# A change to a kernel

A Trainium2 kernel in Tile. Each change is traced through the code before it is run; then its result is given, and at the end why.

## The inputs

From the reference program:

~~~python
D_MODEL = 1024
BATCH = 1
SEQ = 1024
DEPTH = 1
EPS = 1e-6
A_HEAD_DIM = 64
A_HEADS_PER_GROUP = 4
A_GROUPS = ((128, 1), (512, 4), (2048, 16))
A_HEADS = A_HEADS_PER_GROUP * len(A_GROUPS)
A_WIDTH = A_HEADS * A_HEAD_DIM
A_OUT = A_HEADS_PER_GROUP * A_HEAD_DIM
A_ROT_DIM = A_HEAD_DIM // 4
A_ROPE_THETA = 500000.0
B_HEADS = 8
B_NOPE = 64
B_ROPE = 32
B_QK = B_NOPE + B_ROPE
B_V = 64
B_Q_RANK = 512
B_KV_RANK = 256
B_ROPE_THETA = 10000.0
B_BLOCK = 128
B_OUT = B_HEADS * B_V
D_FF = 4 * D_MODEL
IN_A = 3 * A_WIDTH
IN_B = B_Q_RANK + B_KV_RANK + B_ROPE
IN_G = 2 * D_MODEL
IN_TOTAL = IN_A + IN_B + IN_G
kernel_name = "hybrid_dilated_swa_mla_block"
_drawn_inputs = setup_inputs
def setup_inputs(seed: int = 0) -> dict:
    key = jax.random.key(seed)
    ks = jax.random.split(key, 18)
    f = jnp.float32
    def w(k, shape):
        return jax.random.normal(k, shape, f) * (shape[0] ** -0.5)
    def gain(k, n):
        return 1.0 + 0.05 * jax.random.normal(k, (n,), f)
    return {
        "x": jax.random.normal(ks[0], (BATCH, SEQ, D_MODEL), f),
        "norm_mix_pre": gain(ks[1], D_MODEL),
        "w_in": w(ks[2], (D_MODEL, IN_TOTAL)),
        "b_gate": 0.02 * jax.random.normal(ks[3], (IN_G,), f),
        "mla_q_norm": gain(ks[4], B_Q_RANK),
        "mla_w_uq": w(ks[5], (B_Q_RANK, B_HEADS * B_QK)),
        "mla_kv_norm": gain(ks[6], B_KV_RANK),
        "mla_w_ukv": w(ks[7], (B_KV_RANK, B_HEADS * (B_NOPE + B_V))),
        "w_o_a": w(ks[8], (A_OUT, D_MODEL)),
        "w_o_b": w(ks[9], (B_OUT, D_MODEL)),
        "w_out": w(ks[10], (D_MODEL, D_MODEL)),
        "norm_mix_post": gain(ks[11], D_MODEL),
        "norm_mlp_pre": gain(ks[12], D_MODEL),
        "w_ff1": w(ks[13], (D_MODEL, D_FF)),
        "w_ff2": w(ks[14], (D_FF, D_MODEL)),
        "norm_mlp_post": gain(ks[15], D_MODEL),
    }
def setup_inputs(seed=0):
    import zlib
    import numpy as np
    out = dict(_drawn_inputs(seed))
    spreads = {}
    factors = {'b_gate': 8.0}
    for name, (base, spread) in spreads.items():
        noise = np.random.default_rng([zlib.crc32(name.encode()), seed]).standard_normal(out[name].shape)
        drawn = base * np.exp(spread * noise) if base else spread * noise
        out[name] = __import__('jax').numpy.asarray(drawn.astype(out[name].dtype))
    for name, factor in factors.items():
        out[name] = (out[name] * factor).astype(out[name].dtype)
    return out
~~~

## The kernel

This version passes the check below. Parts that the changes do not touch are left out, as marked.

~~~python
from contextlib import ExitStack
import numpy as np
import concourse.bass as bass
import concourse.tile as tile
from concourse import mybir
from concourse.masks import make_identity
from concourse._compat import with_exitstack
F32 = mybir.dt.float32
F32R = mybir.dt.float32r
AF = mybir.ActivationFunctionType
ALU = mybir.AluOpType
AX = mybir.AxisListType
P = 128
S = 1024
D = 1024
KT = D // P
TT = S // P
EPS = 1e-6
BIG = 3.0e38
NEG = -1.0e30
HA = 64
NJ = 4
NQK = 384
QR, KVR, ROPE = 512, 256, 32
BH, BQK, BV = 8, 96, 64
A_SCALE = HA ** -0.5
B_SCALE = BQK ** -0.5
DFF = 4096
def f32(ap):
    return ap.bitcast(F32)
class Filler:
    def __init__(self, gen):
        self.gen, self.credit = gen, 0.0
    def run(self, ns):
        self.credit += ns
        while self.credit > 0 and self.gen is not None:
            try:
                self.credit -= next(self.gen)
            except StopIteration:
                self.gen = None
    def unit(self):
        while self.gen is not None:
            try:
                if next(self.gen) == 0:
                    break
            except StopIteration:
                self.gen = None
        self.credit = 0.0
@with_exitstack
def tile_hybrid_block(ctx: ExitStack, tc: tile.TileContext, a: dict):
    nc = tc.nc
    V, C, G, PE, SP = nc.vector, nc.scalar, nc.gpsimd, nc.tensor, nc.sync
    def pool(stack, name, side="left", **kw):
        return stack.enter_context(tc.tile_pool(name=name, bufs=1, side=side, reuse_waits="tile", **kw))
    def psum_pool(stack, name):
        return stack.enter_context(tc.tile_pool(name=name, bufs=1, space=bass.MemoryType.PSUM, reuse_waits="tile"))
    ctx.enter_context(tc.manual_schedule())
    const = pool(ctx, "const")
    dram = ctx.enter_context(tc.tile_pool(name="dram", bufs=1, space=bass.MemoryType.DRAM))
    zg = [dram.tile([P, S], F32, name=f"zg{i}") for i in range(2 * KT)]
    hd = [dram.tile([P, D], F32, name=f"hd{i}") for i in range(TT)]
    ud = [dram.tile([P, S], F32, name=f"ud{i}") for i in range(DFF // P)]
    st_ps = ExitStack()
    ps = [psum_pool(st_ps, "psA")]
    def wide(name, tag="w", bufs=1):
        return ps[0].tile([P, 1024], F32, tag=tag, name=name, bufs=bufs)
    nbank = [3]
    def bank(name, tag="n", bufs=None):
        return ps[0].tile([P, 512], F32, tag=tag, name=name, bufs=bufs or nbank[0])
    def split(hi, lo, src, sub=None):
        C.copy(hi, src)
        (sub or V).tensor_sub(lo, src, f32(hi))
    def mm3(out, lhs, rhs, first, last):
        (lh, ll), (rh, rl) = lhs, rhs
        PE.matmul(out, lh, rh, start=first, stop=False)
        PE.matmul(out, lh, rl, start=False, stop=False)
        PE.matmul(out, ll, rh, start=False, stop=last)
    gpre = const.tile([P, KT], F32, name="gpre")
    SP.dma_start(gpre, a["g_pre"])
    ident = const.tile([P, P], F32, name="ident")
    make_identity(nc, ident)
    mhalf = const.tile([P, TT], F32, name="mhalf")
    G.memset(mhalf, -0.5)
    bgate = const.tile([P, 2 * KT], F32, name="bgate")
    r = const.tile([P, TT], F32, name="r")
    rr = const.tile([P, TT], F32, name="rr")
    r1 = const.tile([P, TT], F32, name="r1")
    r2 = const.tile([P, TT], F32, name="r2")
    def rsqrt(out, v):
        G.tensor_tensor(out, v, mhalf[:, :v.shape[1]], op=ALU.pow)
    st_oA, st_oB = ExitStack(), ExitStack()
    oA_pool = pool(st_oA, "oA", "right")
    oA = oA_pool.tile([P, 2, S], F32, name="oA")
    rbc = oA_pool.tile([P, S], F32, name="rbc")
    st_xT = ExitStack()
    xT_pool = pool(st_xT, "xT", "right")
    xh = [xT_pool.tile([P, S], F32R, name=f"xh{k}") for k in range(KT)]
    xl = [xT_pool.tile([P, S], F32R, name=f"xl{k}") for k in range(KT)]
    st_w = ExitStack()
    pw = pool(st_w, "pw")
    def fetch(src, rp=pw, bufs=3):
        raw = rp.tile([P, 1024], F32, tag="raw", name="raw", bufs=bufs)
        m = src.shape[-1]
        SP.dma_start(raw[:, :m], src)
        return raw[:, :m]
    def parts(raw, tag="W", size=768, bufs=8, sub=G):
        m = raw.shape[-1]
        hi = pw.tile([P, size], F32R, tag=tag, name=f"{tag}h", bufs=bufs)
        lo = pw.tile([P, size], F32R, tag=tag, name=f"{tag}l", bufs=bufs)
        split(hi[:, :m], lo[:, :m], raw, sub)
        return hi, lo
    def parts_g(raw, sub=G):
        return parts(raw, "wg", 1024, 4, sub)
    class Weight:
        def __init__(self, src, step):
            n = src.shape[-1]
            self.step, self.per = step, (768 // step) * step
            self.src = [src[:, c:min(c + self.per, n)] for c in range(0, n, self.per)]
            self.raw, self.chunks = [], []
        def fetch(self, n=1, **kw):
            for _ in range(n):
                if len(self.raw) < len(self.src):
                    self.raw.append(fetch(self.src[len(self.raw)], **kw))
        def split(self, n=1, sub=G):
            for _ in range(n):
                if len(self.chunks) < len(self.src):
                    if len(self.raw) == len(self.chunks):
                        self.fetch()
                    self.chunks.append(parts(self.raw[len(self.chunks)], sub=sub))
        def __call__(self, i, w=None, o=0):
            c, j = divmod(i * self.step, self.per)
            return tuple(t[:, j + o:j + o + (w or self.step)] for t in self.chunks[c])
    st0 = ExitStack()
    p0 = pool(st0, "p0")
    ss = const.tile([P, TT], F32, name="ss")
# ... lines 136 to 142 left out
    xrow = [fetch(a["x"][t * P:(t + 1) * P, :], p0, 20) for t in range(TT)]
    SP.dma_start(bgate, a["b_gate"])
    for k in range(KT):
        if k % 2 == 0:
            w0.split()
        C.activation(xh[k], xraw[k], AF.Copy, scale=gpre[:, k:k + 1])
# ... lines 149 to 160 left out
        C.activation(xrow[t], xrow[t], AF.Square, accum_out=ss[:, s1])
# ... lines 162 to 167 left out
    ca = pa.tile([P, TT, 16], F32, name="ca")
    sa = pa.tile([P, TT, 16], F32, name="sa")
    madd = pa.tile([P, 256], F32, name="madd")
    m01 = pa.tile([P, 512], F32, name="m01")
    padd = pa.tile([P, P], F32, name="padd")
    p01 = pa.tile([P, P], F32, name="p01")
    SP.dma_start(ca, a["cos_a"])
    SP.dma_start(sa, a["sin_a"])
    SP.dma_start(madd, a["band_add"])
    SP.dma_start(m01, a["band_01"])
    SP.dma_start(padd, a["par_add"])
    SP.dma_start(p01, a["par_01"])
    def tokens(ap, g, b):
        if g == 0:
            return ap[:, b * P:(b + 1) * P]
        d = 4 if g == 1 else 8
        v = ap.rearrange("p (i d) -> p d i", d=d)
        if g == 1:
            return v[:, b // 2, (b % 2) * P:(b % 2 + 1) * P]
        return v[:, b, :]
    QT = pa.tile([HA + 1, 3, S], F32, name="QT")
    KTt = pa.tile([HA + 1, 3, S], F32, name="KTt")
    def rope_a(t, pp):
        tk = pa.tile([P, NQK], F32, tag="tok", name="tok", bufs=3)
        C.activation(tk, pp[:, :NQK], AF.Copy, scale=r[:, t:t + 1])
        v = tk.rearrange("p (h d) -> p h d", d=HA)
        t1 = pa.tile([P, 6, 16], F32, tag="rt", name="rt1", bufs=2)
        t2 = pa.tile([P, 6, 16], F32, tag="rt2", name="rt2", bufs=2)
        bc = lambda x: x.unsqueeze(1).to_broadcast([P, 6, x.shape[-1]])
        V.tensor_mul(t1, v[:, :, 0:16], bc(ca[:, t, :]))
        V.tensor_mul(t2[:, :, 0:8], v[:, :, 8:16], bc(sa[:, t, 0:8]))
        V.tensor_mul(t2[:, :, 8:16], v[:, :, 0:8], bc(sa[:, t, 8:16]))
        V.tensor_add(v[:, :, 0:16], t1, t2)
        return tk
    def turn_a(t, tk):
        tok = slice(t * P, (t + 1) * P)
        pt = bank("ps_qkT")
        for i in range(3):
            PE.transpose(pt[:, i * P:(i + 1) * P], tk[:, i * P:(i + 1) * P], ident)
        pv = pt[:, :3 * P].rearrange("p (h t) -> p h t", h=3)
        C.copy(QT[0:HA, :, tok], pv[0:HA])
        V.tensor_copy(KTt[0:HA, :, tok], pv[HA:P])
    chores = []
# ... lines 211 to 225 left out
    def proj_v(g, w, after=None):
        for b in range(TT):
            if b % 2 == 0:
                vtile = pa.tile([P, 2, 384], F32, tag="v", name=f"v_{g}_{b}", bufs=12)
# ... lines 230 to 241 left out
    def gate_steps():
# ... lines 243 to 246 left out
        for n in range(2 * KT):
# ... lines 248 to 253 left out
            for hf in range(2):
# ... lines 255 to 266 left out
                z = zp[0].tile([P, 512], F32, tag="pA", name="z", bufs=zp[1])
                V.tensor_mul(z, pp, rbc[:, tok])
                SP.dma_start(zg[n][:, tok], z)
                yield 651 if hf == 0 else 0
    gates = Filler(gate_steps())
    mg = pa.tile([P, 3, TT], F32, name="mg")
    def band(b, n):
        return (64 if b == 0 else 0), (192 if b == n - 1 else 256)
    def other(ap, g, b):
        n = TT if g == 0 else 2
        bb = b if g == 0 else b % 2
        lo, hi = band(bb, n)
        t0 = bb * P - 64 + lo
        if g == 0:
            return ap[:, t0:t0 + hi - lo]
        return ap.rearrange("p (i d) -> p d i", d=4)[:, b // 2, t0:t0 + hi - lo]
    def rounded(g):
        qh = pa.tile([HA, S], F32R, tag="qh", name="qh", bufs=1)
        kh = pa.tile([HA, S], F32R, tag="kh", name="kh", bufs=1)
        V.tensor_copy(qh, QT[0:HA, g, :])
        C.copy(kh, KTt[0:HA, g, :])
        return qh, kh
    def maxima(g, b0, qh, kh):
# ... lines 290 to 301 left out
        for b, dst, mask, m in todo:
            junk = pa.tile([P, 256], F32, tag="junk", name="junk", bufs=1)
            V.tensor_tensor_reduce(out=junk[:, :m], in0=dst, in1=mask, scale=1.0, scalar=-BIG,
                                   op0=ALU.add, op1=ALU.max, accum_out=mg[:, g, b:b + 1])
    def shift_a(g):
        row = QT[HA:HA + 1, 0, :]
        for hf in range(2):
# ... lines 309 to 313 left out
            if g == 0:
                C.copy(row[:, hf * 512:hf * 512 + 512], src)
            else:
                d = 4 if g == 1 else 8
                mine = row.rearrange("p (i d) -> p i d", d=d)[:, :, hf * d // 2:(hf + 1) * d // 2]
                V.tensor_max(mine, src.rearrange("p (d i) -> p i d", d=d // 2), mine)
        if g == 2:
            C.copy(QT[HA:HA + 1, 1, :], row)
            V.tensor_copy(QT[HA:HA + 1, 2, :], row)
    def attend_a(j):
# ... lines 324 to 337 left out
        def pv(g, b, rhs, out, bk):
            lhsT = vt[g, b // 2][:, b % 2, pr * 192 + e * 64:pr * 192 + e * 64 + P]
            PE.matmul(out, lhsT, rhs, start=bk not in seen, stop=False, skip_group_check=True)
            seen.add(bk)
        def scores(g, b0):
            pq = bank("ps_sA")
            pt = pa.tile([P, 512], F32, tag="pA", name="pA", bufs=4)
# ... lines 345 to 398 left out
        mine, its = (slice(0, 64), slice(64, 128)) if e == 0 else (slice(64, 128), slice(0, 64))
        C.copy(oA[mine, pr], po[mine])
        if e == 0:
            Lp[0] = pw.tile([P, 1024], F32, tag="raw", name="Lp", bufs=3)
        V.tensor_copy(Lp[0][mine], po[its])
        if e == 1:
            L = Lp[0]
            def norm(c):
                V.reciprocal(L[:, c:c + 256], L[:, c:c + 256])
                V.tensor_mul(oA[:, pr, c:c + 256], oA[:, pr, c:c + 256], L[:, c:c + 256])
            chores.extend(lambda c=c: norm(c) for c in range(0, S, 256))
    Lp = [None]
    wv1 = Weight(a["w_v"][1], 256)
# ... lines 412 to 431 left out
    for g in (1, 2):
# ... lines 433 to 435 left out
        t_ = pa.tile([P, TT], F32, name=f"r_g{g}")
# ... lines 437 to 466 left out
    kvh = pkv.tile([P, 2, S], F32R, name="kvh")
    kvl = pkv.tile([P, 2, S], F32R, name="kvl")
    Qtok = pb.tile([P, TT, BH * BQK], F32, name="Qtok")
    kpe = pb.tile([P, TT, ROPE], F32, name="kpe")
    st1 = ExitStack()
    p1 = pool(st1, "p1")
    cb = p1.tile([P, TT, 32], F32, name="cb")
    sb = p1.tile([P, TT, 32], F32, name="sb")
    SP.dma_start(cb, a["cos_b"])
    SP.dma_start(sb, a["sin_b"])
    qh = p1.tile([P, 4, S], F32R, name="qh")
    ql = p1.tile([P, 4, S], F32R, name="ql")
    gq = p1.tile([P, QR], F32, name="gq")
    gkv = p1.tile([P, KVR], F32, name="gkv")
    SP.dma_start(gq, a["g_q"].partition_broadcast(P))
    SP.dma_start(gkv, a["g_kv"].partition_broadcast(P))
    def rope_b(v, c, s, n):
        t1 = p1.tile([P, n, 32], F32, tag="rb", name="rb1", bufs=2)
        t2 = p1.tile([P, n, 32], F32, tag="rc", name="rb2", bufs=2)
        V.tensor_mul(t1, v, c)
        V.tensor_mul(t2[:, :, 0:16], v[:, :, 16:32], s[:, :, 0:16])
        V.tensor_mul(t2[:, :, 16:32], v[:, :, 0:16], s[:, :, 16:32])
        V.tensor_add(v, t1, t2)
    def low_rank(parts, rank, gain, dh, dl, extra=0):
        nb = rank // P
        late = []
        def turn(t, qn):
            tok = slice(t * P, (t + 1) * P)
            pt = bank("ps_lrT")
            for i in range(nb):
                PE.transpose(pt[:, i * P:(i + 1) * P], qn[:, i * P:(i + 1) * P], ident)
            split(dh[:, :, tok], dl[:, :, tok], pt[:, :rank].rearrange("p (k t) -> p k t", k=nb))
        for t in range(TT):
# ... lines 500 to 504 left out
            qn = p1.tile([P, QR], F32, tag="qn", name="qn", bufs=3)
            fac = p1.tile([P, 2], F32, tag="fac", name="fac", bufs=3)
# ... lines 507 to 517 left out
            if len(late) > 1:
                turn(*late.pop(0))
        return lambda: turn(*late.pop(0))
    zp[:] = p1, 2
    wq0 = Weight(a["w_q"][:, :3072], 256)
# ... lines 523 to 533 left out
    def w_half(i):
        return lambda k: wq0(2 * k + i) if k < 6 else tuple(t[:, (2 * k + i - 12) * 256:][:, :256] for t in wq1)
    gates.unit()
    gates.unit()
# ... lines 538 to 546 left out
    def up_q(t):
        tok = slice(t * P, (t + 1) * P)
        for c in range(2):
            pp = bank("ps_uq", "d")
            for k in range(4):
                mm3(pp[:, :384], (qh[:, k, tok], ql[:, k, tok]), wuq(k, 384, c * 384), k == 0, k == 3)
            C.copy(Qtok[:, t, c * 384:(c + 1) * 384], pp[:, :384])
        bc = lambda x: x[:, t, :].unsqueeze(1).to_broadcast([P, BH, 32])
        rope_b(Qtok[:, t, :].rearrange("p (h d) -> p h d", d=BQK)[:, :, 64:96], bc(cb), bc(sb), BH)
    for t in range(TT):
# ... lines 557 to 560 left out
    NR = BQK + 1
    KTh = [pk_.tile([NR, S], F32R, name=f"KTh{i}") for i in range(3)]
    KTl = [pk_.tile([NR, S], F32R, name=f"KTl{i}") for i in range(3)]
    QTh = [pk_.tile([NR, S], F32R, name=f"QTh{i}") for i in range(2)]
    QTl = [pk_.tile([NR, S], F32R, name=f"QTl{i}") for i in range(2)]
# ... lines 566 to 572 left out
    def keys_b(pr, hf, tag="d"):
        tok = slice(hf * 512, hf * 512 + 512)
        pp = bank("ps_kB", tag)
        for k in range(2):
            o = slice(k * 512 + pr * P, k * 512 + pr * P + P)
            mm3(pp, (wuk[0][:, o], wuk[1][:, o]), (kvh[:, k, tok], kvl[:, k, tok]), k == 0, k == 1)
        def take(e):
            i = (2 * pr + e) % 3
            split(KTh[i][0:64, tok], KTl[i][0:64, tok], pp[e * 64:e * 64 + 64])
        return take
    def queries_b(h, hf):
        e = h % 2
        tok = slice(hf * 512, hf * 512 + 512)
        pq = bank("ps_qB", "d")
        for t in range(4):
            PE.transpose(pq[0:BQK, t * P:(t + 1) * P], Qtok[:, hf * 4 + t, h * BQK:(h + 1) * BQK], ident)
        split(QTh[e][0:BQK, tok], QTl[e][0:BQK, tok], pq[0:BQK])
    mx = {}
    def max_b(h, t):
        if t == 0:
            mx[h] = pk_.tile([P, 2, TT], F32, tag="mx", name="mx", bufs=2)
        for hf in range(2):
            pq = bank("ps_mB", "d")
            PE.matmul(pq, QTh[h % 2][0:BQK, t * P:(t + 1) * P],
                      KTh[h % 3][0:BQK, hf * 512:hf * 512 + 512], start=True, stop=True)
            V.reduce_max(mx[h][:, hf, t:t + 1], pq, axis=AX.X)
        if t == TT - 1:
            V.tensor_max(mx[h][:, 0], mx[h][:, 0], mx[h][:, 1])
    def shift_b(h, hf):
        pq = bank("ps_mBT", "d")
        for t in range(4):
            PE.transpose(pq[0:NR, t * P:(t + 1) * P], mx[h][:, 0, hf * 4 + t:hf * 4 + t + 1].to_broadcast([P, NR]), ident)
        C.copy(QTh[h % 2][96:97, hf * 512:hf * 512 + 512], pq[96:97])
    take = [keys_b(0, hf, "n") for hf in range(2)]
    toks = [slice(hf * 512, hf * 512 + 512) for hf in range(2)]
# ... lines 608 to 611 left out
    for hf in range(2):
        C.copy(KTh[0][64:96, toks[hf]], pks[hf][0:ROPE])
        take[hf](0)
    for hf in range(2):
# ... lines 616 to 639 left out
    oB = oB_pool.tile([P, 4, S], F32, name="oB")
    stM = ExitStack()
    pm_ = pool(stM, "pm")
    def values_b(bt, b):
# ... lines 644 to 648 left out
        for u in range(2):
            vtile = pm_.tile([P, 2, 192], F32R, tag="vB", name=f"vB_{bt}_{b}_{u}", bufs=24)
# ... lines 651 to 656 left out
    def scores_b(h, b, hf, on_act):
# ... lines 658 to 660 left out
        pf = pm_.tile([P, 512], F32, tag="pf", name="pf", bufs=2)
        ph = pm_.tile([P, 512], F32R, tag="ph", name="ph", bufs=4)
        pl = pm_.tile([P, 512], F32R, tag="pl", name="pl", bufs=4)
        C.activation(pf, pq, AF.Exp, scale=B_SCALE)
        if on_act:
            C.copy(ph, pf)
        else:
            V.tensor_copy(ph, pf)
        G.tensor_sub(pl, pf, f32(ph))
        return ph, pl
    def end_b(h, hf, po):
        c = slice(hf * 512, hf * 512 + 512)
        mine, its = (slice(0, 64), slice(64, 128)) if h % 2 == 0 else (slice(64, 128), slice(0, 64))
        if h % 2 == 0 and hf == 0:
            LpB[h // 2] = pw.tile([P, 1024], F32, tag="raw", name="LpB", bufs=3)
        C.copy(oB[mine, h // 2, c], po[mine])
        V.tensor_copy(LpB[h // 2][mine, c], po[its])
    def norm_b(pr, c, n=P, rows=slice(0, P)):
        c = slice(c * n, c * n + n)
        V.reciprocal(LpB[pr][rows, c], LpB[pr][rows, c])
        if rows.stop == P:
            V.tensor_mul(oB[:, pr, c], oB[:, pr, c], LpB[pr][:, c])
    LpB, pos = {}, {}
    late = []
    def values_times(h, b, hf, ph, pl):
        if b == 0:
            pos[h, hf] = bank("ps_oB", "o", 2)
        o = slice((h % 2) * 64, (h % 2) * 64 + P)
        vtile = vB[h // 2, b]
        mm3(pos[h, hf], (vtile[:, 0, o], vtile[:, 1, o]), (ph, pl), b == 0, b == TT - 1)
        if b == TT - 1:
            end_b(h, hf, pos[h, hf])
    w_o = []
    oh, ol = {}, {}
    def parts_out(i, src, hi, lo):
        oh[i], ol[i] = hi, lo
        split(hi, lo, src)
    def halves_out(i, src):
        for hf in range(2):
            hi, lo = [pw.tile([P, 768], F32R, tag="W", name="ohw", bufs=8)[:, :512] for _ in range(2)]
            parts_out((i, hf), src[:, hf * 512:hf * 512 + 512], hi, lo)
    def wg_out(i, steps):
        wg = [pw.tile([P, 1024], F32R, tag="wg", name="ohg", bufs=4) for _ in range(2)]
        steps.append(lambda: parts_out(2 + i, oB[:, i], *wg))
    for h in range(BH):
        odd = h % 2
        side = [[] for _ in range(2 * TT)]
        first = 6 if odd else 3
        if h + 1 < BH:
            for hf in range(2):
                if odd:
                    side[2 * hf].append(lambda hf=hf: take.__setitem__(hf, keys_b((h + 1) // 2, hf)))
                    for e in range(2):
                        side[2 * hf + e].append(lambda hf=hf, e=e: take[hf](e))
                side[3 * odd + hf].append(lambda hf=hf: queries_b(h + 1, hf))
                side[(14 if odd else 12) + hf].append(lambda hf=hf: shift_b(h + 1, hf))
            for t in range(TT):
                side[first + t].append(lambda t=t: max_b(h + 1, t))
        else:
            wg_out(1, side[6])
            side[11].append(lambda: halves_out(4, oB[:, 2]))
            side[0].append(lambda: w_o.append(fetch(a["w_o"][0])))
            side[3].append(lambda: w_o.append(parts(w_o.pop())))
            side[4].append(lambda: w_o.append(fetch(a["w_o"][1])))
            side[13].append(lambda: w_o.append(parts(w_o.pop())))
            for c in range(TT):
                side[3 + c + c // 3].append(lambda c=c: norm_b(3, c, rows=slice(0, 64)))
        if h == 5:
            wg_out(0, side[5])
        if h == 6:
            for i in range(2):
                side[2 * i].append(lambda i=i: parts_out(i, oA[:, i], kvh[:, i], kvl[:, i]))
        if h == 0:
            for b in range(TT):
                side[b].append(lambda b=b: values_b(0, b))
        if h == 2:
            for b in range(TT):
                side[2 * b + 1].append(lambda b=b: values_b(1, b))
        if h > 1:
            if not odd:
                for c in range(5):
                    side[11 + c].append(lambda c=c: norm_b(h // 2 - 1, c))
            else:
                for c in range(5, TT):
                    side[(c - 4 if h == 7 else c + 8)].append(lambda c=c: norm_b((h - 2) // 2, c))
        for i in range(2 * TT):
            b, hf = divmod(i, 2)
# ... lines 748 to 757 left out
        V.reciprocal(LpB[3][64:, n], LpB[3][64:, n])
        G.tensor_mul(oB[:, 3, n], oB[:, 3, n], LpB[3][:, n])
    stM.close()
    stK.close()
    stB.close()
    st_ps.close()
    st_ps = ExitStack()
    ps[0] = psum_pool(st_ps, "psE")
    stG = ExitStack()
    pg = pool(stG, "pg")
    last_h = pg.tile([P, S], F32R, name="last_h")
    last_l = pg.tile([P, S], F32R, name="last_l")
    oh[5], ol[5] = last_h, last_l
    def signal(f, hf):
        tok = slice(hf * 512, hf * 512 + 512)
        sg = []
        for i in range(2):
            s_ = pg.tile([P, 512], F32, tag="sg", name="sg", bufs=12)
            SP.dma_start(s_, zg[2 * f + i][:, tok])
            sg.append(s_)
        return sg
    def sigmoids(f):
        for hf in range(2):
            for i, s_ in enumerate(sgs[f, hf]):
                C.activation(s_, s_, AF.Sigmoid, bias=bgate[:, i * KT + f:i * KT + f + 1])
    def parts_w(raw):
        hi, lo = [pg.tile([P, 768], F32R, tag="wo", name="wog", bufs=4) for _ in range(2)]
        split(hi, lo, raw, G)
        return hi, lo
    sgs = {(f, hf): signal(f, hf) for f in range(2) for hf in range(2)}
    sigmoids(0)
    for c in range(4):
        n = slice(c * 256, c * 256 + 256)
        split(last_h[:, n], last_l[:, n], oB[:, 3, n], G)
    st_oB.close()
    st_oA.close()
    st_act = ExitStack()
    act_pool = pool(st_act, "act", "right")
    acth = act_pool.tile([P, KT, S], F32R, name="acth")
    actl = act_pool.tile([P, KT, S], F32R, name="actl")
    st_wo = ExitStack()
    pwo = pool(st_wo, "pwo", "right")
    def parts_o(raw, p, bufs, sub=G):
        hi = p.tile([P, 1024], F32R, tag="wo", name="woh", bufs=bufs)
        lo = p.tile([P, 1024], F32R, tag="wo", name="wol", bufs=bufs)
        split(hi, lo, raw, sub)
        return [(hi[:, :512], lo[:, :512]), (hi[:, 512:], lo[:, 512:])]
    def product(pp, f, hf, ks, w, first, last):
        tok = slice(hf * 512, hf * 512 + 512)
        for k in ks:
            c = slice(k * P, (k + 1) * P)
            o = (oh[k, hf], ol[k, hf]) if k == 4 else (oh[k][:, tok], ol[k][:, tok])
            mm3(pp, (w[0][:, c], w[1][:, c]), o, k == first, k == last)
    def mix(f, hf, pa_, pb_):
        tok = slice(hf * 512, hf * 512 + 512)
        sg = sgs.pop((f, hf))
        for i, pp in enumerate((pa_, pb_)):
            V.tensor_mul(sg[i], pp, sg[i])
        V.tensor_add(sg[0], sg[0], sg[1])
        C.copy(acth[:, f, tok], sg[0])
        G.tensor_sub(actl[:, f, tok], sg[0], f32(acth[:, f, tok]))
    wo = []
    pend = []
    def finish(f, w, pp):
        for hf in range(2):
            product(pp[hf][1], f, hf, range(5, 6), w, 2, 5)
            mix(f, hf, *pp[hf])
    raw_o = {f: fetch(a["w_o"][f]) for f in (2,)}
    for f in range(KT):
        if f + 2 < KT:
            for hf in range(2):
                sgs[f + 2, hf] = signal(f + 2, hf)
        if f + 3 < KT:
            raw_o[f + 3] = fetch(a["w_o"][f + 3])
        if f in (2, 3, 4, 5):
            raw_wo = fetch(a["w_out"][0, f - 2])
        pp = [[bank("ps_o", "n", 8) for _ in range(2)] for _ in range(2)]
        for hf in range(2):
            product(pp[hf][0], f, hf, range(2), w_o[f], 0, 1)
        for hf in range(2):
            product(pp[hf][1], f, hf, range(2, 5), w_o[f], 2, 5)
        if f + 1 < KT:
            sigmoids(f + 1)
        pend.append((f, w_o[f], pp))
        if f:
            for q in pend:
                finish(*q)
            pend = []
        if f + 2 < KT:
            w_o.append(parts_w(raw_o[f + 2]))
        if f in (2, 3, 4, 5):
            wo += parts_o(raw_wo, pwo, 8)
    stG.close()
    st_kv.close()
    st_w.close()
    st_ps.close()
    st_ps = ExitStack()
    ps[0] = psum_pool(st_ps, "psF")
    st_q = ExitStack()
    pq_ = pool(st_q, "pq")
    gain = pq_.tile([P, D], F32, name="gain")
    SP.dma_start(gain, a["g_mlp"].partition_broadcast(P))
    HD, HF = KT // 2, DFF // 2 // P
    NOP = 17
    def fetch_f(src, p=None, tag="raw", bufs=4):
        raw = (p or pq_).tile([P, 1024], F32, tag=tag, name="raw_f", bufs=bufs)
        SP.dma_start(raw, src)
        return raw
    def op_parts(src, sub=G):
        hi = pq_.tile([P, 512], F32R, tag="op", name="oph", bufs=NOP)
        lo = pq_.tile([P, 512], F32R, tag="op", name="opl", bufs=NOP)
        split(hi, lo, src, sub)
        return hi, lo
    stO = ExitStack()
    po_ = pool(stO, "po")
    gpost = po_.tile([P, D], F32, name="gpost")
    sq = const.tile([P, 4, TT], F32, name="sq")
    SP.dma_start(gpost, a["g_post"].partition_broadcast(P))
    h1 = [po_.tile([P, 512], F32, name=f"h1_{t}") for t in range(TT)]
    wo1 = []
    xts = {}
    def out_mm(nh, t, w):
        tok = slice(t * P, (t + 1) * P)
        pp = bank("ps_mix", "n", 4)
        for k in range(KT):
            mm3(pp, (acth[:, k, tok], actl[:, k, tok]), w[k], k == 0, k == KT - 1)
        return pp
    def mean_rsqrt(out, i, t):
        s1 = slice(t, t + 1)
        V.tensor_scalar(sq[:, i, s1], sq[:, i, s1], 1.0 / D, EPS, op0=ALU.mult, op1=ALU.add)
        rsqrt(out[:, s1], sq[:, i, s1])
    def junk():
        return po_.tile([P, D], F32, tag="junk", name="junk2")
    def residual(t, pp, eng):
        s1 = slice(t, t + 1)
        o = po_.tile([P, 512], F32, tag="o2", name="o2", bufs=1)
        V.scalar_tensor_tensor(h1[t], h1[t], r1[:, s1], gpost[:, :512], op0=ALU.mult, op1=ALU.mult)
        eng.tensor_add(xts[t][:, :512], h1[t], xts[t][:, :512])
        V.scalar_tensor_tensor(o, pp, r1[:, s1], gpost[:, 512:], op0=ALU.mult, op1=ALU.mult)
        V.tensor_add(xts[t][:, 512:], o, xts[t][:, 512:])
        C.activation(junk(), xts[t], AF.Square, accum_out=sq[:, 2, s1])
        SP.dma_start(hd[t], xts[t])
    def norm_h(t):
        V.scalar_tensor_tensor(xts[t], xts[t], r2[:, t:t + 1], gain, op0=ALU.mult, op1=ALU.mult)
    def turn_h(t, xt):
        pt = wide("ps_hT", bufs=2)
        for k in range(KT):
            PE.transpose(pt[:, k * P:(k + 1) * P], xt[:, k * P:(k + 1) * P], ident)
        return pt.rearrange("p (k t) -> p k t", k=KT)
    def keep(t, src, k0=0):
        tok = slice(t * P, (t + 1) * P)
        C.copy(acth[:, k0:, tok], src[:, k0:])
        return lambda: V.tensor_sub(actl[:, k0:, tok], src[:, k0:], f32(acth[:, k0:, tok]))
    for t in range(TT):
        pp = out_mm(0, t, wo)
        if t == TT - 1:
            for i in range(2):
                wo1 += parts_o(fetch_o[i], pwo, 8, V)
        C.copy(h1[t], pp)
        C.activation(pp, pp, AF.Square, accum_out=sq[:, 0, t:t + 1])
        if t in (1, 3):
            wo1 += parts_o(fetch_o, po_, 4)
        if t in (0, 2):
            fetch_o = fetch_f(a["w_out"][1, t // 2])
        if t == 4:
            fetch_o = [fetch_f(a["w_out"][1, i]) for i in (2, 3)]
    def fetch_x(t):
        xts[t] = fetch_f(a["x"][t * P:(t + 1) * P, :], tag="x")
    raw1, ops1, s1s = {}, {}, {}
    nz = [4]
    late1 = {}
    def fetch_w1(f):
        raw1[f] = fetch_f(a["w_ff1"][f])
    def parts_x(f):
        ops1["a11", f] = op_parts(raw1[f][:, :512])
        ops1["a12", f] = op_parts(raw1[f][:, 512:])
    def times(out, w, b, first, last):
        for k in range(HD):
            c = slice(k * P, (k + 1) * P)
            (wh, wl), (bh, bl) = w, b(k)
            PE.matmul(out, wh[:, c], bh, start=first and k == 0, stop=False, skip_group_check=True)
            PE.matmul(out, wh[:, c], bl, start=False, stop=False, skip_group_check=True)
            PE.matmul(out, wl[:, c], bh, start=False, stop=k == HD - 1, skip_group_check=True)
    def half(i, j):
        tok = slice(j * 512, j * 512 + 512)
        return lambda k: (acth[:, i * HD + k, tok], actl[:, i * HD + k, tok])
    def tmp(tag="tS", bufs=8):
        return pw_.tile([P, 512], F32, tag=tag, name=tag, bufs=bufs)
    def work():
        return tmp("wk", 7)
    def relu2(f, j, z):
        o = pq_.tile([P, 512], F32, tag="uo", name="uo", bufs=4)
        V.scalar_tensor_tensor(o, z, 0.0, z, op0=ALU.max, op1=ALU.mult)
        SP.dma_start(ud[f][:, j * 512:j * 512 + 512], o)
    def p1_1(f):
        pa_ = bank("ps_z1", "n", nz[0])
        times(pa_, ops1.pop(("a11", f)), half(0, 0), True, True)
        s1s[f] = [pa_]
    def take_1(f):
        s1s[f].append(work())
        C.copy(s1s[f][1], s1s[f][0])
    def p2_1(f):
        pa_ = s1s[f][0]
        times(pa_, ops1.pop(("a12", f)), half(1, 0), False, True)
    def out_1(f):
        z = work()
        C.copy(z, s1s[f][0])
        relu2(f, 0, z)
    def sums_1(f, new=tmp):
        (a11, _), (a21, a22) = raw_1(f), raw_1(f + HF)
        sa, sb_ = new(), new()
        V.tensor_add(sa, a21, a22)
        V.tensor_sub(sb_, sa, a11)
        return sa, sb_
    def raw_1(f):
        return raw1[f][:, :512], raw1[f][:, 512:]
    def parts_1(f, x):
        (a11, a12), (a21, a22) = raw_1(f), raw_1(f + HF)
        if x:
            ops1["a11", f] = op_parts(a11)
        s1, s2 = sums_1(f)
        yield
        ops1["s2", f] = op_parts(s2)
        ops1["s1", f] = op_parts(s1)
        yield
        if x:
            ops1["a12", f] = op_parts(a12)
        yield from parts_1b(f, s2)
    def parts_1b(f, s2):
        (a11, a12), (a21, a22) = raw_1(f), raw_1(f + HF)
        s3, s4 = tmp(), tmp()
        V.tensor_sub(s3, a11, a21)
        V.tensor_sub(s4, a12, s2)
        yield
        ops1["s3", f] = op_parts(s3)
        ops1["s4", f] = op_parts(s4)
        yield
        ops1["a22", f] = op_parts(a22)
        yield
    def unit_y(f, x=None):
        g = f + HF
        if x:
            p1_1(f)
            take_1(f)
        pa_, s1 = s1s[f]
        pb_, pc_ = bank("ps_zb", "b", 3), bank("ps_zc", "c", 3)
        times(pb_, ops1.pop(("s2", f)), tT(0), True, True)
        u2 = work()
        V.tensor_add(u2, s1, pb_)
        yield
        times(pc_, ops1.pop(("s1", f)), half(0, 1), True, True)
        s15 = work()
        V.tensor_add(s15, s1, pc_)
        if x:
            p2_1(f)
            out_1(f)
        yield
        times(pb_, ops1.pop(("s3", f)), tT(1), False, True)
        V.tensor_add(s15, s15, pb_)
        relu2(g, 1, s15)
        yield
        times(pc_, ops1.pop(("s4", f)), half(1, 1), False, True)
        V.tensor_add(u2, u2, pc_)
        relu2(f, 1, u2)
        yield
        times(pb_, ops1.pop(("a22", f)), tT(2), False, True)
        V.tensor_add(s1, s1, pb_)
        relu2(g, 0, s1)
        yield
    sq4 = lambda x: x.rearrange("p (k t) -> p k t", k=HD)
    def whole_b(b, i):
        tk = slice(b * P, (b + 1) * P)
        r_ = sq4(tmp())
        G.tensor_add(r_, f32(acth[:, i * HD:(i + 1) * HD, tk]), f32(actl[:, i * HD:(i + 1) * HD, tk]))
        return r_
    def copy_12(src):
        t3 = sq4(tmp())
        C.copy(t3, src[:, :HD])
        return t3
    def spread(t, src, t3, r11, r21):
        b = t - HD
        tk, tok = slice(b * P, (b + 1) * P), slice(t * P, (t + 1) * P)
        p22 = src[:, HD:]
        t1, t2 = [sq4(tmp()) for _ in range(2)]
        V.tensor_sub(t1, t3, r11)
        V.tensor_sub(t2, p22, t1)
        V.tensor_sub(t3, p22, t3)
        G.tensor_sub(r21, r21, t2)
        again = [whole_b(b + 1, 0)] if b + 1 < HD else []
        for s_, hi, lo, eng in ((t2, Th[0][:, :, tk], Tl[0][:, :, tk], V), (t1, acth[:, :HD, tok], actl[:, :HD, tok], V),
                                (t3, Th[1][:, :, tk], Tl[1][:, :, tk], V), (r21, Th[2][:, :, tk], Tl[2][:, :, tk], G)):
            split(hi, lo, s_, eng)
        return again + [whole_b(b + 1, 1)] if again else None
    def tT(i):
        return lambda k: (Th[i][:, k], Tl[i][:, k])
    fetch_x(0)
    pps, turned = {}, {}
    fill = [(p1_1, 0, 1), (p1_1, 2, 3), (p2_1, 0, 1), (p2_1, 2, 3)]
    for t in range(TT + 4):
        if t + 1 < TT:
            fetch_x(t + 1)
        if t < TT:
            pps[t] = out_mm(1, t, wo1)
            C.activation(junk()[:, :512], pps[t], AF.Square, accum_out=sq[:, 1, t:t + 1])
            V.tensor_add(sq[:, 0, t:t + 1], sq[:, 0, t:t + 1], sq[:, 1, t:t + 1])
            mean_rsqrt(r1, 0, t)
        else:
            do, *fs = fill[t - TT]
            for f in fs:
                do(f)
        low = None
        if 3 <= t < TT + 3:
            src = turn_h(t - 3, xts.pop(t - 3))
            turned[t - 3] = src
            if t > TT and t - 3 > HD + 1:
                b12.append(copy_12(src))
            low = keep(t - 3, src, 0 if t - 3 < HD else HD)
        loads = 3 <= t < 7
        if loads:
            parts_x(t - 3)
        if 1 <= t <= TT:
            residual(t - 1, pps.pop(t - 1), V if loads else G)
        if low and t < TT:
            low()
        if t == TT:
            stO.close()
            st_wo.close()
            st_T = ExitStack()
            pT_ = pool(st_T, "pT", "right")
            Th = [pT_.tile([P, HD, 512], F32R, name=f"Th{i}") for i in range(3)]
            Tl = [pT_.tile([P, HD, 512], F32R, name=f"Tl{i}") for i in range(3)]
            st_w2 = ExitStack()
            pw_ = pool(st_w2, "pw2")
            again = [whole_b(0, i) for i in range(2)]
            b12 = [copy_12(turned[HD])]
            b12.append(copy_12(turned[HD + 1]))
        if TT <= t < TT + 2:
            take_1(2 * (t - TT))
            take_1(2 * (t - TT) + 1)
        if 2 <= t < TT + 2:
            norm_h(t - 2)
        if 1 <= t <= TT:
            mean_rsqrt(r2, 2, t - 1)
        if low and t == TT:
            low()
        if TT <= t:
            again = spread(t - 4, turned.pop(t - 4), b12.pop(0), *again)
            if t == TT:
                s1, s2 = sums_1(0, work)
                ops1["s2", 0] = op_parts(s2)
                ops1["s1", 0] = op_parts(s1)
            if low and t > TT:
                low()
            if t == TT + 3:
                for f in range(4):
                    out_1(f)
            if t == TT + 3:
                for _ in parts_1b(0, sums_1(0)[1]):
                    pass
        if 2 <= t < 6:
            fetch_w1(t - 2)
        if 6 <= t < 10:
            fetch_w1((0, HF, 1, 1 + HF)[t - 6])
    SP.dma_start(gain, a["g_last"].partition_broadcast(P))
    CHUNKS = [[0]] + [[c, c + 1] for c in range(1, HF - 1, 2)] + [[HF - 1]]
    NCH = len(CHUNKS) - 1
    ru, rw, ts, tt = {}, {}, {}, {}
    ops2 = {}
    def fetch_2(c, i):
        if i < 2 * len(CHUNKS[c]):
            f = CHUNKS[c][i // 2] + (i % 2) * HF
            even = c % 2 == 0
            ru[c, i] = fetch_f(ud[f], *((pq_, "x") if even else (p2_, "ru")))
            rw[c, i] = fetch_f(a["w_ff2"][f * P:(f + 1) * P, :], *((pq_, "raw") if even else (p2_, "rw")))
    ORDER = (1, 6, 5, 2, 3, 7, 4)
    def parts_2(c, n, p):
        (a11, a21), (a12, a22) = [(r_[:, :512], r_[:, 512:]) for r_ in (ru[c, 2 * p], ru[c, 2 * p + 1])]
        (b11, b12), (b21, b22) = [(r_[:, :512], r_[:, 512:]) for r_ in (rw[c, 2 * p], rw[c, 2 * p + 1])]
        if n == 6:
            ts[c, p], tt[c, p] = [tmp(), tmp()], [work(), work()]
        if n == 1:
            return a11, b11
        if n == 2:
            return a12, b21
        (s1, s2), (t1, t2) = ts[c, p], tt[c, p]
        if n == 6:
            V.tensor_add(s1, a21, a22)
            G.tensor_sub(t1, b12, b11)
            V.tensor_sub(s2, s1, a11)
            G.tensor_sub(t2, b22, t1)
            return s2, t2
        if n == 5:
            return s1, t1
        if n == 3:
            V.tensor_sub(s2, a12, s2)
            return s2, b22
        if n == 7:
            V.tensor_sub(s1, a11, a21)
            G.tensor_sub(t1, b22, b12)
            return s1, t1
        G.tensor_sub(t2, b21, t2)
        return a22, t2
    NOW = 10
    steps2 = [(c, n) for c in range(NCH) for n in ORDER]
    def ready_2(i):
        if i >= len(steps2):
            yield
            return
        c, n = steps2[i]
        src = [parts_2(c, n, p) for p in range(len(CHUNKS[c]))]
        right = (pq_, "op", NOP) if c == 0 and n in (1, 6) else (p2_, "opw", NOW)
        todo = []
        for p in range(len(src)):
            for x, (q, tag, bufs), eng in zip(src[p], ((pq_, "op", NOP), right), (V, G)):
                hi = q.tile([P, 512], F32R, tag=tag, name="oph", bufs=bufs)
                lo = q.tile([P, 512], F32R, tag=tag, name="opl", bufs=bufs)
                C.copy(hi, x)
                todo.append((eng, hi, lo, x))
            ops2[c, n, p] = [(t_[1], t_[2]) for t_ in todo[-2:]]
        yield
        for eng, hi, lo, x in todo:
            eng.tensor_sub(lo, x, f32(hi))
    st_ps.close()
    st_ps = ExitStack()
    ps[0] = psum_pool(st_ps, "psZ")
    nz[0] = 2
    for f in range(HF):
        x = f >= 4
        if f + 2 < HF:
            fetch_w1(f + 2)
            fetch_w1(f + 2 + HF)
        more = parts_1(f + 1, f + 1 >= 4) if f + 1 < HF else iter(())
        for i, _ in enumerate(unit_y(f, x)):
            next(more, None)
            if f == HF - 1:
                fetch_2(0, i)
        if f == HF - 1:
            for i in range(2):
                for _ in ready_2(i):
                    pass
    st_T.close()
    st_act.close()
    st_2 = ExitStack()
    p2_ = pool(st_2, "p2", "right")
    R1, R5, R6 = [p2_.tile([P, HD, 512], F32, name=f"R{i}") for i in (1, 5, 6)]
    R23, R47 = [p2_.tile([P, HD, D], F32, name=f"R{i}") for i in (23, 47)]
    R = {1: R1, 5: R5, 6: R6, 2: R23[:, :, :512], 3: R23[:, :, 512:], 4: R47[:, :, :512], 7: R47[:, :, 512:]}
    st_ps.close()
    st_ps = ExitStack()
    ps[0] = psum_pool(st_ps, "psY")
    def product_2(c, n, b, py, first=True):
        for p in range(len(CHUNKS[c])):
            (lh, ll), (rh, rl) = ops2[c, n, p]
            col = slice(b * P, (b + 1) * P)
            out = py[:, (b % 2) * 512:(b % 2) * 512 + 512]
            for l, r_, e in ((lh, rh, 0), (lh, rl, 1), (ll, rh, 2)):
                PE.matmul(out, l[:, col], r_, start=first and p == 0 and e == 0, stop=p == len(CHUNKS[c]) - 1 and e == 2,
                          skip_group_check=True)
    sf = const.tile([P, 3, TT], F32, name="sf")
    hres = {}
    def end_sum(t, y, h=None):
        j = p2_.tile([P, D], F32, tag="junk", name="j2")
        c = slice(0, D) if h is None else slice(h * 512, h * 512 + 512)
        C.activation(j[:, c], y[:, c], AF.Square, accum_out=sf[:, h or 0, t:t + 1])
    def end_scale(t):
        s1 = slice(t, t + 1)
        if t == TT - 1:
            V.tensor_add(sf[:, 0, s1], sf[:, 0, s1], sf[:, 1, s1])
        V.tensor_scalar(sf[:, 0, s1], sf[:, 0, s1], 1.0 / D, EPS, op0=ALU.mult, op1=ALU.add)
        rsqrt(sf[:, 2, s1], sf[:, 0, s1])
    def end_norm(t, c):
        y = ys[t]
        V.scalar_tensor_tensor(y[:, c], y[:, c], sf[:, 2, t:t + 1], gain[:, c], op0=ALU.mult, op1=ALU.mult)
    def end_store(t, c, eng):
        y = ys[t]
        eng.tensor_add(y[:, c], y[:, c], hres[t][:, c])
        SP.dma_start(a["out"][t * P:(t + 1) * P, c], y[:, c])
    def both(eng, x, y):
        eng.tensor_add(x, x, y)
    uo, wo2 = {}, {}
    def parts_u(c, j):
        n = slice(j * 512, j * 512 + 512)
        uo[j] = [op_parts(ru[c, i][:, n], V) for i in range(2)]
    def parts_w2(c):
        for i in range(2):
            for nh in range(2):
                x = rw[c, i][:, nh * 512:nh * 512 + 512]
                hi, lo = [p2_.tile([P, 512], F32R, tag="opw", name="oph", bufs=NOW) for _ in range(2)]
                split(hi, lo, x, G)
                wo2[i, nh] = hi, lo
    for i, (c, n) in enumerate(steps2):
        k = i % len(ORDER)
        last = c == NCH - 1
        more = ready_2(i + 2)
        next(more)
        for j in range(2):
            py = wide("ps_y", bufs=4)
            for b in (2 * j, 2 * j + 1):
                product_2(c, n, b, py)
            py2 = py.rearrange("p (b c) -> p b c", b=2)
            acc = R[n][:, 2 * j:2 * j + 2]
            if c:
                V.tensor_add(acc, acc, py2)
            elif j:
                V.tensor_copy(acc, py2)
            else:
                C.copy(acc, py2)
            next(more, None)
        if k < 4:
            fetch_2(c + 1, k)
        if last:
            if n == 1:
                both(G, R[2], R[1])
            if n == 6:
                both(V, R[6], R[1])
            if n == 5:
                both(G, R[3], R[5])
                both(V, R[3], R[6])
                both(V, R[7], R[6])
            if n == 7:
                parts_w2(NCH)
            if n == 4:
                parts_u(NCH, 0)
                parts_u(NCH, 1)
                both(V, R[4], R[7])
                both(V, R[7], R[5])
            if n in (7, 4):
                for t in range(4) if n == 7 else range(4, TT):
                    hres[t] = fetch_f(hd[t], *((pq_, "x" if t < 2 else "raw") if t < 4 else (p2_, "ru")))
    whole, halves = slice(0, D), [slice(0, 512), slice(512, D)]
    ys = [R23[:, b] for b in range(HD)] + [R47[:, b] for b in range(HD)]
    for t in range(TT):
        if t:
            end_scale(t - 1)
        col = slice(t % HD * P, t % HD * P + P)
        py = wide("ps_y", bufs=4)
        for nh in range(2):
            ns = slice(nh * 512, nh * 512 + 512)
            for i in range(2):
                uh, ul = uo[t // HD][i]
                mm3(py[:, ns], (uh[:, col], ul[:, col]), wo2[i, nh], i == 0, i == 1)
        if t < TT - 1:
            V.tensor_add(ys[t], ys[t], py)
            end_sum(t, ys[t])
        else:
            for nh in range(2):
# ... lines 1304 to 1316 left out
def _tables():
    pos = np.arange(S, dtype=np.float32)
    def cs(theta, rot):
        half = rot // 2
        inv = np.float32(theta) ** (-(np.arange(half, dtype=np.float32) * np.float32(2.0) / np.float32(rot)))
        ang = (pos[:, None] * inv.astype(np.float32)[None, :]).astype(np.float64)
        c, s = np.cos(ang).astype(np.float32), np.sin(ang).astype(np.float32)
        lay = lambda x: np.ascontiguousarray(x.reshape(TT, P, rot).transpose(1, 0, 2))
        return lay(np.concatenate([c, c], 1)), lay(np.concatenate([-s, s], 1))
    ca, sa = cs(500000.0, 16)
# ... lines 1327 to 1331 left out
    return {
        "cos_a": ca, "sin_a": sa, "cos_b": cb, "sin_b": sb,
        "band_add": np.where(band, f(0), f(NEG)).astype(f),
        "band_01": np.tile(band.astype(f), (1, 2)),
# ... lines 1336 to 1338 left out
def _kmajor(w, n):
    k, m = w.shape
    return np.ascontiguousarray(w.reshape(k // P, P, m // n, n).transpose(2, 1, 0, 3).reshape(m // n, P, (k // P) * n))
def _layout(i):
    x = i["x"][0]
    w_in = i["w_in"]
    col = lambda v: np.ascontiguousarray(v.reshape(-1, P).T)
    qk = w_in[:, :1536].reshape(D, 2, 12, HA)
    w_qk = np.stack([_kmajor(np.concatenate([qk[:, s, h] for h in (j, j + 4, j + 8) for s in (0, 1)], 1), NQK)[0]
# ... lines 1348 to 1368 left out
def kernel(**inputs):
# ... lines 1370 to 1373 left out
    for name, v in _layout({k: np.asarray(v) for k, v in inputs.items()}).items():
        arrays[f"in_{name}"] = v
        aps[name] = nc.dram_tensor(f"in_{name}", v.shape, mybir.dt.from_np(v.dtype), kind="ExternalInput").ap()
    aps["out"] = nc.dram_tensor("out_0", (S, D), F32, kind="ExternalOutput").ap()
# ... lines 1378 to 1382 left out
~~~

## The check

Each version is built for the chip and then run in the instruction-level simulator with its race detector on. The run must end, and the outputs must be finite and agree with the reference within bounds. A version can fail by a data race, a semaphore race, a deadlock, NaN or inf, wrong values, a read of memory that it has not written, or a refusal by the build. The simulator fills memory that was never written with NaN and refuses most reads of bytes that still belong to an earlier tile. Tile gives a tile its slot at its first write; tiles of one tag take their slots in the order in which the code first writes them, while other ready work may be reordered; a deadlock over slots is found when the kernel is built. The race detector takes semaphore waits and drains, with what follows from them, as order. Queue order serves between TensorE's matmuls and transposes, except in the row-tile case below; on another engine it does not order a compute instruction's write after an earlier compute instruction's read, whatever the distance. It also counts as data races, when nothing orders them, two engines on one PSUM bank and 32-partition quadrant, reads included; two matmuls from different row tiles of one tiling mode into one bank and quadrant; and two Pool instructions in which different Q7 cores both read or both write the same 16 partitions, the cores being counted from each operand's start partition. A wait on an engine's compute instruction covers its earlier compute instructions. Most reads of SBUF or PSUM bytes last written under another tensor's name are refused, padding included.

## Change 1, to the kernel above

~~~diff
--- before.py
+++ after.py
@@ -945,8 +945,10 @@
         return pw_.tile([P, 512], F32, tag=tag, name=tag, bufs=bufs)
     def work():
         return tmp("wk", 7)
+    def act_tile():
+        return pq_.tile([P, 512], F32, tag="uo", name="uo", bufs=4)
     def relu2(f, j, z):
-        o = pq_.tile([P, 512], F32, tag="uo", name="uo", bufs=4)
+        o = act_tile()
         V.scalar_tensor_tensor(o, z, 0.0, z, op0=ALU.max, op1=ALU.mult)
         SP.dma_start(ud[f][:, j * 512:j * 512 + 512], o)
     def p1_1(f):
@@ -960,9 +962,12 @@
         pa_ = s1s[f][0]
         times(pa_, ops1.pop(("a12", f)), half(1, 0), False, True)
     def out_1(f):
-        z = work()
-        C.copy(z, s1s[f][0])
-        relu2(f, 0, z)
+        o = act_tile()
+        C.activation(o, s1s[f][0], AF.Relu)
+        def square():
+            V.tensor_mul(o, o, o)
+            SP.dma_start(ud[f][:, :512], o)
+        return square
     def sums_1(f, new=tmp):
         (a11, _), (a21, a22) = raw_1(f), raw_1(f + HF)
         sa, sb_ = new(), new()
@@ -1010,7 +1015,7 @@
         V.tensor_add(s15, s1, pc_)
         if x:
             p2_1(f)
-            out_1(f)
+            out_1(f)()
         yield
         times(pb_, ops1.pop(("s3", f)), tT(1), False, True)
         V.tensor_add(s15, s15, pb_)
@@ -1051,7 +1056,7 @@
     def tT(i):
         return lambda k: (Th[i][:, k], Tl[i][:, k])
     fetch_x(0)
-    pps, turned = {}, {}
+    pps, turned, outs = {}, {}, []
     fill = [(p1_1, 0, 1), (p1_1, 2, 3), (p2_1, 0, 1), (p2_1, 2, 3)]
     for t in range(TT + 4):
         if t + 1 < TT:
@@ -1101,6 +1106,8 @@
         if low and t == TT:
             low()
         if TT <= t:
+            if t == TT + 3:
+                outs = [out_1(f) for f in range(4)]
             again = spread(t - 4, turned.pop(t - 4), b12.pop(0), *again)
             if t == TT:
                 s1, s2 = sums_1(0, work)
@@ -1108,9 +1115,9 @@
                 ops1["s1", 0] = op_parts(s1)
             if low and t > TT:
                 low()
-            if t == TT + 3:
-                for f in range(4):
-                    out_1(f)
+            for out in outs:
+                out()
+            outs = []
             if t == TT + 3:
                 for _ in parts_1b(0, sums_1(0)[1]):
                     pass
~~~

### Trace

1. The diff, hunk by hunk.
 - Hunk 1: new helper `act_tile()` makes the `pq_` tile tag "uo", [128,512] F32, bufs=4. `relu2` calls it and is otherwise unchanged.
 - Hunk 2: `out_1(f)` no longer takes a "wk" tile. ScalarE writes Relu of the PSUM bank `s1s[f][0]` into a "uo" tile. It returns `square`, which does `V.tensor_mul(o, o, o)` and the DMA to `ud[f][:, :512]`.
 - Hunk 3: `unit_y` calls `out_1(f)()`.
 - Hunk 4: `outs` starts as an empty list.
 - Hunk 5: at t == TT+3 the four Relus are issued before `spread`.
 - Hunk 6: the four squares are issued where `out_1` stood, then `outs` is emptied.

2. Arithmetic. The old path gave `max(z,0) * z`. For z=2 that is 4; for z=-3 it is 0*-3 = -0. The new path gives relu(z) squared: 4 and 0. The values agree apart from the sign of zero. The product writes the same `ud[f]` columns 0:512 that `relu2(f, 0, z)` wrote, since j=0 gives 0:512. No column is lost: `unit_y` still writes `ud[f]` half 1 and both halves of `ud[g]`.

3. Legality. ScalarE may read fp32 PSUM and write SBUF. `AF.Relu` takes no bias, as the `AF.Square` and `AF.Exp` calls also do. The Trainium skill (ScalarE: Activation LUTs) states that relu sits in every table set and belongs to the functions with the tightest error budget, so accuracy is no concern. `V.tensor_mul(o, o, o)` has two SBUF inputs at the same start partition and an output equal to its input, element for element; `tensor_tensor` has no 2-port mode, so halves are not streamed out of order. Both tiles are [128,512].

4. Is the PSUM bank complete when Relu is issued earlier? At t=8..11, `fill` runs `p1_1(0,1)`, `p1_1(2,3)`, `p2_1(0,1)`, `p2_1(2,3)`. The moved line is at t=11, after `do(f)` for `p2_1(2)` and `p2_1(3)` in the same trip. So every accumulation into all four "n" banks precedes the Relu in the code, and the dependency through the bank orders ScalarE after the last matmul. `take_1` at t=8 and t=9 has already read the first partial product, before `p2_1`. The bank holds the full sum. No matmul touches those banks afterwards until `st_ps.close()`, after which "psZ" reuses them with waits. In `unit_y`, `p2_1(f)` likewise stands directly before `out_1(f)()`.

5. Are four "uo" slots enough when four tiles are written before any is released? The printed users of "uo" are `relu2` and `out_1`. No `relu2` runs before t=11, since its callers are `out_1` and `unit_y`. At t=11 Relu f=0,1,2,3 take slots 0,1,2,3, all fresh. The squares come after `spread`, then four DMAs release them. The fifth tile is `relu2(g, 1, s15)` in `unit_y(0)`; it waits for DMA f=0, issued earlier in the code. Four live tiles fit exactly, so nothing waits on a later instruction.

6. Does moving the first write of "uo" to ScalarE create a cycle in later trips? Take f=4: `take_1(4)`, `p2_1(4)`, then Relu into "uo". It waits for the DMA of the tile four back: unit 3 writes three tiles and unit 2 its last one, so that DMA is `relu2(g,0,...)` of unit 2, already issued. That DMA waits for an earlier VectorE instruction. On the SP queue, what stands ahead of it is such as `fetch_w1`, needing "raw" slots freed by `parts_1`: five `yield`s in it against five in `unit_y`, so `parts_1(f+1)` is fully issued within trip f. All edges point backward in the code. For f=15 (last) nothing new is added; "uo" is then followed by `fetch_2` reads of `ud`.

7. Do the vanished "wk" tiles upset the seven slots? New first-write order: T0, T1, s1, s2, T2, T3, then u2_0, s15_0. Under strict rotation s15_0 would land on T0, whose last read is `relu2(g, 0, s1)` at the end of `unit_y(0)`: a possible deadlock? The earlier version had T0, T1, s1, s2, T2, T3, z0, z1, where z1 would have met T0 in the same way before `unit_y(0)` even began, and that version builds; so a free slot is taken rather than a fixed successor. s1 and s2 are consumed by `op_parts` at t=8 and are free. At `unit_y(0)` the live tiles are T0..T3, u2 and s15: six of seven. At f≥4 they are T, u2 and s15. This closes with room to spare.

8. Hazards inside a tile. Relu (ScalarE) to multiply (VectorE) is a cross-engine read after write, multiply to DMA another; both go through the same tile `o`, so Tile derives the waits. The next writer of the slot waits on the DMA's completion, which itself followed the multiply. ScalarE overwriting what VectorE wrote is therefore ordered through the DMA, not through a queue. The removed `C.copy(z, ...)` and `relu2`'s read of z took the waits belonging to z; the wait for the PSUM bank is now on the Relu.

9. Neighbours. At t=11 the Relus precede `spread`'s `C.copy` calls on ScalarE. They wait for `p2_1(2,3)`, whose operands come from `parts_x` at t=3..6 and `acth` tokens 0..511, all written earlier; none depends on `spread(11)`. `spread` receives the unchanged `turned.pop(7)` and `b12`. PSUM: ScalarE reads "n" banks while VectorE reads the "w" banks of `turned`, separate tiles that share no bank.

10. Names. `outs` is set before the loop, filled only at t=11 and emptied the same trip, so each square runs once. For t=8..10 the loop is empty. The loop name `out` is a parameter or local in the printed nested functions, so nothing is shadowed. `square` captures its own `o` and `f` per call of `out_1`.

11. Weighing. No fault was found. The riskiest new access is the four simultaneous Relu writes into "uo" at t=11; `bufs=4` with no earlier `relu2` closes it. The second is the "wk" order, closed by six live tiles in seven slots. Left-out lines do not touch this region in the printed diff. The forecast is that the version passes.

Verdict before the run: it passes the check (chance of passing: 92 in 100).

### Result

The version passed the check.

## Why change 1 passed

A near version deadlocked:

~~~text
DeadlockException: Deadlock detected!
Tile wk_9920 (needed by I-9921, InstTensorCopy from kernel.py::964) is waiting for a slot of tag 'wk' (without tag= or offset=, a tile's tag is its name) of pool 'pw2' (bufs=7); all of that tag's slots are held by wk_9731, wk_9733, wk_9809, wk_9811, wk_9914, wk_9916, wk_9918.
If the tiles on a line above must be live at the same time, raise bufs= for their tag or give some of them another tag.
  line 1380, in kernel: with tile.TileContext(nc) as tc:
~~~

From that version to this one:

~~~diff
--- before.py
+++ after.py
@@ -946,6 +946,8 @@
     def work():
         return tmp("wk", 7)
+    def act_tile():
+        return pq_.tile([P, 512], F32, tag="uo", name="uo", bufs=4)
     def relu2(f, j, z):
-        o = pq_.tile([P, 512], F32, tag="uo", name="uo", bufs=4)
+        o = act_tile()
         V.scalar_tensor_tensor(o, z, 0.0, z, op0=ALU.max, op1=ALU.mult)
         SP.dma_start(ud[f][:, j * 512:j * 512 + 512], o)
@@ -961,7 +963,10 @@
         times(pa_, ops1.pop(("a12", f)), half(1, 0), False, True)
     def out_1(f):
-        z = work()
-        C.copy(z, s1s[f][0])
-        return lambda: relu2(f, 0, z)
+        o = act_tile()
+        C.activation(o, s1s[f][0], AF.Relu)
+        def square():
+            V.tensor_mul(o, o, o)
+            SP.dma_start(ud[f][:, :512], o)
+        return square
     def sums_1(f, new=tmp):
         (a11, _), (a21, a22) = raw_1(f), raw_1(f + HF)
~~~

The place most likely to break is t == TT + 3, where `outs = [out_1(f) for f in range(4)]` now runs before `spread` and the four squares run after it. Whatever `out_1` allocates is therefore live four times at once. At that moment tag "wk" already holds the four `take_1` tiles `s1s[0..3][1]`, which `unit_y` reads later; `s1` and `s2` from `sums_1(0, work)` were consumed at t == TT.

In the near version `z = work()` asked for four more: 4 + 4 = 8 against `tmp("wk", 7)`. The message fits: seven holders, and `wk_9920`, needed by an InstTensorCopy, waits. Likely the holders are the four `take_1` tiles plus three z, and `wk_9920` is the fourth z. A z is released by its `relu2`, which under `tc.manual_schedule()` stands behind `spread`'s VectorE work; that work waits for `spread`'s `C.copy` calls, which stand behind the fourth z copy on ScalarE, so no slot could free.

Here `o = act_tile()` takes the four from tag "uo", `bufs=4`. No earlier "uo" tile exists, because `relu2` first runs in `unit_y(0)`. Squaring in place with `V.tensor_mul(o, o, o)` means no second tile is needed before release.

The rule, tiles that must be live together need as many slots, comes from the message. In the kernel before the change each copy was followed at once by its own `relu2`, so the z tiles never had to be live together.

The trace in hindsight. The forecast was right. Step 5 decided it: four Relu tiles in four fresh "uo" slots. Step 7 covers the other half, the relief of "wk", although it counts live tiles at `unit_y(0)` (six of seven) and not at t=11, where only the four `take_1` tiles are held.

Step 5 is false in "its callers are out_1 and unit_y": after the change `out_1` calls `act_tile()`, and `relu2` is called only from `unit_y`. The conclusion stands.

Step 7 inferred that a free slot is taken rather than a fixed successor. The near message supports this: likely two of the three z tiles reused the slots of `s1` and `s2` while the older `take_1` tiles stayed held. The pass settles the build's slot question; a chip run is not run.

To carry over. When a change issues several producers ahead of all their consumers, count every tile of that tag which must be live at that moment, including those held for later code, against `bufs`.
